# A change to a kernel

A Trainium2 kernel in raw Bass. Each change is traced through the code before it is run; then its result is given, and at the end why.

## The inputs

From the reference program:

~~~python
D_MODEL = 1024
BATCH = 1
SEQ = 256
DEPTH = 2
HEAD_DIM = 64
MIX_WIDTH = D_MODEL
MOBA_HEADS = 6
MLSTM_HEADS = 4
SWA_Q_HEADS = 6
SWA_KV_HEADS = 2
MOBA_WIDTH = MOBA_HEADS * HEAD_DIM
MLSTM_WIDTH = MLSTM_HEADS * HEAD_DIM
SWA_Q_WIDTH = SWA_Q_HEADS * HEAD_DIM
SWA_KV_WIDTH = SWA_KV_HEADS * HEAD_DIM
MOBA_BLOCK = 256
MOBA_TOPK = 3
MOBA_Q_CHUNK = 64
MLSTM_CHUNK = 64
CONV_WIDTH = 4
SWA_WINDOW = 128
ROPE_THETA = 10000.0
D_FF = 4 * D_MODEL
NORM_EPS = 1e-6
IN_SPLITS = (MOBA_WIDTH, MOBA_WIDTH, MOBA_WIDTH, SWA_Q_WIDTH, SWA_KV_WIDTH, SWA_KV_WIDTH, 2 * MLSTM_WIDTH, MLSTM_WIDTH, MLSTM_WIDTH, MLSTM_HEADS, MLSTM_HEADS)
IN_WIDTH = sum(IN_SPLITS)
GRID_W = 64
CTX_LEN = 256
N_Q_HEADS = 8
N_KV_HEADS = 2
GQA_GROUP = N_Q_HEADS // N_KV_HEADS
ATTN_WIDTH = N_Q_HEADS * HEAD_DIM
KV_WIDTH = N_KV_HEADS * HEAD_DIM
CONV_GROUPS = 4
CONV_WIDTH_2 = CONV_GROUPS * 64
CONV_K = 3
FOURIER_GROUPS = 4
FOURIER_GROUP_DIM = 64
N_BRANCHES = 3
D_FF_2 = 4 * D_MODEL
Q_BLOCK = 128
def setup_inputs(seed=0):
    out = dict(first_inputs(seed))
    for name, value in second_inputs(seed + 1).items():
        if name != "x":
            out[name + "_2"] = value
    return out
def setup_inputs(seed=0):
    import zlib
    import numpy as np
    out = dict(_drawn_inputs(seed))
    spreads = {}
    factors = {'conv_b': 4.109,
     'igate_b': 41.654,
     'mlstm_norm': 4.577,
     'moba_q_norm': 8.0,
     'moba_k_norm': 8.0,
     'swa_q_norm': 8.0,
     'swa_k_norm': 8.0,
     'swa_sinks': 3.645,
     'ctx_2': 8.0,
     'c_ctx_2': 3.045,
     'b_mod_2': 4.688,
     'g_norm1_2': 4.441,
     'g_norm2_2': 3.526,
     'g_q_2': 8.0,
     'g_k_2': 8.0}
    for name, (base, spread) in spreads.items():
        noise = np.random.default_rng([zlib.crc32(name.encode()), seed]).standard_normal(out[name].shape)
        drawn = base * np.exp(spread * noise) if base else spread * noise
        out[name] = __import__('jax').numpy.asarray(drawn.astype(out[name].dtype))
    for name, factor in factors.items():
        out[name] = (out[name] * factor).astype(out[name].dtype)
    return out
~~~

## The kernel

This version passes the check below. Parts that the changes do not touch are left out, as marked.

~~~python
from contextlib import ExitStack
from itertools import islice
import numpy as np
import concourse.bass as bass
from concourse import mybir
F32 = mybir.dt.float32
F32R = mybir.dt.float32r
ALU = mybir.AluOpType
ACT = mybir.ActivationFunctionType
AX_X = mybir.AxisListType.X
P = 128
D = 1024
KT = D // P
S = 256
NT = S // P
DEPTH = 2
DH = 64
# ... lines 18 to 34 left out
QH, KVH = 8, 2
RAW_N, HL_N = 6, 4
CW = 2048
SPLIT_LEAD = 3
N1 = 12 + 4 + 32
GR1 = 11
UC1 = 18
# ... lines 42 to 47 stand in the diff
class Slot:
    made = 0
    def __init__(self, c, groups, step=1):
        self.c, self.here, self.step, self.n = c, groups > 0, step, 2 * groups
# ... lines 52 to 69 left out
class Pass:
    def __init__(self, p):
        self.p, self.layer, self.stream = p, (0, 0, 1)[p], (1, 0, 0)[p]
# ... lines 73 to 89 left out
        self.mlp = DEPTH + p
        self.qk = p + mini
        self.att = 16 * p
# ... lines 93 to 99 stand in the diff
MT_BANK = (1, 0, 1)
PASSES = []
for _p in range(3):
# ... lines 103 to 110 left out
        self.q, self.stream = q, 1 if mini else q.stream
# ... lines 112 to 115 left out
K_ID, K_ONE, K_TRI = 0, 128, 256
# ... lines 117 to 122 left out
def shape_constants():
# ... lines 124 to 138 left out
    cols = np.tile(np.arange(64, dtype=np.float32)[:, None] * inv2, (S // 64, 1))
# ... lines 140 to 157 left out
def build(nc, a, out):
    with ExitStack() as ctx:
        at = [16512]
        def sb(name, shape, dt=F32, where=None):
            size = 4 * int(np.prod(shape[1:]))
            offset = at[0] if where is None else where
            if where is None:
                at[0] += (size + 31) // 32 * 32
            return nc.alloc_sbuf_tensor_at(name, shape, dt, offset=offset)
        def sem(name):
            return ctx.enter_context(nc.semaphore(name))
        at_raw = at[0]
        RAW = sb("RAW", [P, RAW_N, CW])
        HI = sb("HI", [P, HL_N, CW], F32R)
        LO = sb("LO", [P, RAW_N, CW], F32R, at_raw)
        X = sb("X", [P, NT, D])
        at_ah = at[0]
        AH = sb("AH", [P, KT, S], F32R)
        AL = sb("AL", [P, KT, S], F32R)
        at_yn = at[0]
# ... lines 178 to 184 left out
        PM = sb("PM", [P, 2, 512])
        at_pt = at[0]
        PTS = sb("PTS", [P, 2, 512])
        CT = sb("CT", [P, K_W])
        PAR = sb("PAR", [P, 256])
        MOD = sb("MOD", [P, DEPTH, 48, 2])
# ... lines 191 to 198 left out
        SSQ = sb("SSQ", [P, 2, NT])
# ... lines 200 to 204 left out
        NB = sb("NB", [P, MOBA_H + SWA_H, 2])
        SUM = sb("SUM", [P, MOBA_H + SWA_H, 2])
# ... lines 207 to 217 left out
        NM2 = sb("NM2", [P, QH, 2])
        SM2 = sb("SM2", [P, QH, 2])
        RN2 = sb("RN2", [P, QH, 2])
# ... lines 221 to 239 left out
        HIDH = sb("HIDH", [P, 2, 4, S], F32R, at_z)
        HIDL = sb("HIDL", [P, 2, 4, S], F32R, at_z + 8192)
        GA = sb("GA", [P, NT, 3 * D], F32, at_z)
        ZN = sb("ZN", [P, NT, 1024], F32, at_z + 24576)
        M2 = sb("M2", [P, NT, D], F32, at_z + 24576)
        A12 = sb("A12", [P, 2, 2, S], F32, at_yn)
        YT = sb("YT", [P, QH // 2, S], F32, at_yn + 4096)
        UB = sb("UB", [P, 3, 2, S], F32, at_pm)
        TM = sb("TM", [P, 2, 512], F32, at_pt)
        DGB = sb("DGB", [P, 8, P], F32, at_z)
        at_end = at[0]
        at[0] = at_scratch
        CTX = sb("CTX", [P, NT, D])
        QK2 = sb("QK2", [P, NT, 12, DH])
        at_qt2 = at[0]
        QT2 = sb("QT2", [P, 4, S])
        KTB = sb("KTB", [P, 2, 2 * S])
        VB = sb("VB", [P, 2 * NT, P])
        GTB = sb("GTB", [P, D], F32, at_qt2)
# ... lines 259 to 264 left out
        IDM = CT[:, K_ID:K_ID + P]
        ONES = CT[:, K_ONE:K_ONE + P]
        TRI = CT[:, K_TRI:K_TRI + P]
        PS = ctx.enter_context(nc.psum_tensor("PS", [P, 8, 512], F32))
# ... lines 269 to 274 left out
        s_used = sem("chunk_used")
        s_gfree = sem("group_evacuated")
        s_ufree = sem("ubank_evacuated")
# ... lines 278 to 344 left out
        s_qc2 = sem("qk2_transposed_copied")
# ... lines 346 to 351 left out
        s_yl = sem("branches_low")
        s_s2 = sem("scores2")
        s_n2 = sem("row_max2")
        s_x2 = sem("exp2_done")
        s_r2 = sem("exp2_sum_inverted")
        s_e2 = sem("probs2_scaled")
        s_ath = sem("attention_high")
        s_atl = sem("attention_low")
        s_t2 = sem("probs2_transposed")
        s_p2 = sem("probs2_copied")
        s_o2 = sem("head2_output")
        s_oe2 = sem("head2_output_copied")
        s_bg = sem("merge_step_done")
        s_mf = sem("merge_bank_free")
# ... lines 366 to 374 left out
        s_gt = sem("gate_rows")
# ... lines 376 to 440 left out
        def scaled_by(e):
            return norm_scale(e.q, 0, e.stream)
# ... lines 443 to 451 stand in the diff
        @block.sync
        def _(sp):
            sp.dma_start(X[:, :, :], a["x"][0].rearrange("(t p) d -> p t d", p=P)).then_inc(s_xin, 16)
            def load(c, src, kt, n):
                if c >= RAW_N:
                    sp.wait_ge(s_used, c - RAW_N + 1 + HL_N)
                if c == 1:
                    sp.wait_ge(s_cst, 16 * N_CONST)
                dst = RAW[:, c % RAW_N, 0:kt * n].rearrange("p (a n) -> p a n", a=kt)
                sp.dma_start(dst, src).then_inc(s_raw[c % RAW_N], 16)
            n_row = [0]
            def rows(dst, src):
                sp.dma_start(dst, src.partition_broadcast(P)).then_inc(s_row, 16)
# ... lines 465 to 515 left out
        def _(act):
            def cast(dst, src):
                return nc.scalar.copy(dst, src)
# ... lines 519 to 555 left out
            def sum_squares(src, free=None, m=NO_SLOT, junk=YN):
                for half in range(2):
# ... lines 558 to 561 left out
                    cols = slice(512 * half, 512 * half + 512)
                    for t in range(NT):
                        out = YN[:, t, cols] if junk is YN else junk[:, 2 * (NT * half + t):2 * (NT * half + t) + 2, :]
                        last = nc.scalar.activation(out, src[:, t, cols], ACT.Square, scale=D ** -0.5,
                                                    accum_out=SSQ[:, half, t:t + 1])
                last.then_inc(s_ss, 1)
            def high(n, scale=None, shift=None, steps=range(4)):
                for s in steps:
                    act.wait_ge(s_tp, n + s - steps[0] + 1)
                    dst = AH[:, 2 * s:2 * s + 2, :].rearrange("p a n -> p (a n)")
# ... lines 572 to 624 left out
            for l in range(DEPTH):
                L = LAYERS[l]
# ... lines 627 to 683 left out
                def exps(pair):
                    for h in (2 * pair, 2 * pair + 1):
                        act.wait_ge(s_nb, h0 + h + 1)
                        nc.scalar.activation(PM[:, h % 2, 0:128], PM[:, h % 2, 0:128], ACT.Exp, scale=ISC,
                                             bias=NB[:, h, 0:1], accum_out=SUM[:, h, 0:1])
                        nc.scalar.activation(PM[:, h % 2, 128:384], PM[:, h % 2, 128:384], ACT.Exp, scale=ISC,
                                             bias=NB[:, h, 1:2], accum_out=SUM[:, h, 1:2]).then_inc(s_e, 1)
# ... lines 691 to 708 left out
                act.wait_ge(s_gfree, g0 + 8)
# ... lines 710 to 716 left out
                act.wait_ge(s_gfree, g0 + 9)
# ... lines 718 to 723 left out
                cast(QK[:, :, NQK + 1, :], QK[:, :, NQK - 2, :]).then_inc(s_qsw, 1)
# ... lines 725 to 737 left out
                nc.scalar.activation(SKE[:, :, :], SKE[:, :, :], ACT.Exp).then_inc(s_sko, 1)
# ... lines 739 to 747 left out
                act.wait_ge(s_used, L.c_o + 2 + 1 + HL_N)
                high(4 * t0 + 8, gain, steps=(0, 1))
                ahead(L.c_o + 3)
                act.wait_ge(s_used, L.c_o + 3 + 1 + HL_N)
# ... lines 752 to 761 stand in the diff
                    last = nc.scalar.activation(dg[:, k, :], IDM, ACT.Identity,
                                                scale=MOD[:, q.layer, M_GT[n] + k, q.stream:q.stream + 1])
                last.then_inc(s_dgb, 1)
            def gate_rows(n, banks, factor):
                act.wait_ge(s_gt, n + 1)
                for j in range(2):
                    last = nc.scalar.activation(GTB[:, 512 * j:512 * j + 512], PS[:, banks[j], :], ACT.Identity,
                                                scale=factor)
                last.then_inc(s_gtc, 1)
# ... lines 771 to 786 left out
            def tile_squares(q, t, R):
                for half in range(2):
                    act.wait_ge(s_mx, 4 * q.p + 2 * t + half + 1)
                    cols = slice(512 * half, 512 * half + 512)
                    last = nc.scalar.activation(YN[:, t, cols], R[:, t, cols], ACT.Square, scale=D ** -0.5,
                                                accum_out=SSQ[:, half, t:t + 1])
# ... lines 793 to 798 stand in the diff
                    copy_group(0, q.c - 1, ZN[:, :, N_K:1024], 256)
                    act.wait_ge(s_gfree, q.g + 2)
                    cast(VB[:, 2:4, :], ZN[:, :, N_V:1024])
# ... lines 802 to 809 left out
                if q.mini:
                    act.wait_ge(s_qk2, q.qk)
                    cast(QK2[:, :, 10, :], QK2[:, :, 9, :])
                    cast(QK2[:, :, 11, :], QK2[:, :, 8, :]).then_inc(s_qw2, 1)
                rows_out(q.m_in, q.mod_banks)
                qt0 = 3 * q.p + (1 if q.mini else 0)
                for k in range(19):
                    ahead(q.ck(k))
                    if MOD_K < k <= MOD_K + q.m_o.n and k % 2:
                        j = (k - MOD_K) // 2 - 1
                        act.wait_ge(s_used, q.m_o.at(2 * j + 1) + 1 + HL_N)
                        cast(ROWS[:, j % 2, :], PS[:, 3, :]).then_inc(s_mrow, 1)
                    if k == 18:
                        act.wait_ge(s_yc, q.p + 1)
                        act.wait_ge(s_fyc, q.p + 1)
                        act.wait_ge(s_used, q.ck(17) + 1 + HL_N)
                        cast(AH[:, 0:2, :], YC[:, :, :])
                        cast(AH[:, 2:4, :], YF[:, :, :]).then_inc(s_yh, 1)
                    if k == 0 and not q.mini:
                        act.wait_ge(s_gfree, q.g + 2)
                    if k < 3:
# ... lines 831 to 837 stand in the diff
                        copy_group(1, q.ck(k), ZN[:, :, N_Q:N_K], 512)
                    if k == 6:
                        copy_group(0, q.ck(k), ZN[:, :, N_K:1024], 256)
                        act.wait_ge(s_gfree, g0 + 3 + 2)
                        nc.scalar.activation(QK2[:, :, 0:10, :].rearrange("p t h d -> p t (h d)"), ZN[:, :, N_Q:N_V],
                                             ACT.Square).then_inc(s_sq2, 1)
                        cast(VB[:, 2 * q.stream:2 * q.stream + 2, :], ZN[:, :, N_V:1024])
                        act.wait_ge(s_fa, q.p + 1)
                        for j in range(2):
                            last = cast(A12[:, j, :, :].rearrange("p a n -> p (a n)"), PS[:, 6 + j, :])
                        last.then_inc(s_fac, 1)
# ... lines 849 to 860 stand in the diff
                        cast(QK2[:, :, 11, :], QK2[:, :, 8, :]).then_inc(s_qw2, 1)
                        for j in range(2):
# ... lines 863 to 892 stand in the diff
                gate_rows(2 * q.p, (4, 5), 0.5)
                ahead(q.ck(20))
                merged_high(q, 0)
                ahead(q.ck(21))
                ahead(q.ck(22))
                ahead(q.c_o)
# ... lines 899 to 910 left out
            for half in range(2):
                act.wait_ge(s_gfree, LP.g + GR2 - 1 + half + 2)
                cols = slice(512 * half, 512 * half + 512)
                act.dma_start(out[0].rearrange("(t p) d -> p t d", p=P)[:, :, cols], X[:, :, cols]).then_inc(s_out, 16)
            act.wait_ge(s_out, 32)
        @block.vector
        def _(dve):
# ... lines 918 to 922 left out
            tt, ts, stt = nc.vector.tensor_tensor, nc.vector.tensor_scalar, nc.vector.scalar_tensor_tensor
# ... lines 924 to 934 left out
            def norm(n, m, src):
                dve.wait_ge(s_ss, n + 1)
                stt(MS[:, 0:2], SSQ[:, 0, :], EPS, SSQ[:, 1, :], ALU.add, ALU.add).then_inc(s_ms, 1)
# ... lines 938 to 965 left out
            def add_group(c, half, res=X, gate=None, g=None, var=None):
                dve.wait_ge(s_used, c + 1 + HL_N)
                cols = slice(512 * half, 512 * half + 512)
# ... lines 969 to 1041 left out
            for l in range(DEPTH):
                L = LAYERS[l]
# ... lines 1044 to 1231 left out
                for j in range(4):
                    g = L.m_o.g + j
                    tt(MOD[:, g // 12, 4 * (g % 12):4 * (g % 12) + 4, :],
                       PS[:, 3, 8 * j:8 * j + 8].rearrange("p (c s) -> p c s", s=2),
                       PAR[:, 128 + 48 * (g // 12) + 4 * (g % 12):132 + 48 * (g // 12) + 4 * (g % 12)].unsqueeze(2)
                       .to_broadcast((P, 4, 2)), ALU.add).then_inc(s_modc, 1)
# ... lines 1238 to 1251 left out
            def head_squares(q, n, h1):
# ... lines 1253 to 1256 left out
                ts(MS[:, 0:w], MS[:, 0:w], 1.0 / DH, EPS, ALU.mult, ALU.add).then_inc(s_ms, 1)
            def head_norm(q, m, h1, signal):
# ... lines 1259 to 1266 left out
                        last = tt(h, h, GQ2[:, q.layer:q.layer + 1, i:i + 1, :].to_broadcast((P, NT, a2 - a1, DH)),
                                  ALU.mult)
# ... lines 1269 to 1276 stand in the diff
                ga = GA[:, t, D * b + 512 * half:D * b + 512 * half + 512]
                dst = M2[:, t, cols] if b == 0 else TM[:, n % 2, :]
                stt(dst, ga, 1.0, PS[:, q.step(t, n) % 4, :], ALU.add, ALU.mult).then_inc(s_mf, 1)
                if b:
                    dve.wait_ge(s_mf, q.step(t, n) + 1)
                    last = tt(M2[:, t, cols], M2[:, t, cols], TM[:, n % 2, :], ALU.add)
                    if n == 5:
                        last.then_inc(s_m2, 1)
                    else:
                        link(last)
            def output_step(q, t, half, R):
                if t == 0:
                    dve.wait_ge(s_bg, 10 * q.p + 8 + half + 1)
                else:
                    dve.wait_ge(s_used, q.c_o + 2 * half + 1 + 1 + HL_N)
                cols = slice(512 * half, 512 * half + 512)
                n = q.step(t, 6 + half)
                tt(TM[:, half, :], PS[:, n % 4, :], GTB[:, cols], ALU.mult).then_inc(s_mf, 1)
                dve.wait_ge(s_mf, n + 1)
                tt(R[:, t, cols], TM[:, half, :], R[:, t, cols], ALU.add).then_inc(s_mx, 1)
            def merged_low(q, t):
                for b in range(2):
                    part = slice(4 * b, 4 * b + 4), slice(128 * t, 128 * t + 128)
                    dve.wait_ge(s_th, q.tile(0, t, b) + 1)
                    tt(AL[:, part[0], part[1]], PS[:, 6 + b, :].rearrange("p (a n) -> p a n", a=4),
                       AH[:, part[0], part[1]].bitcast(F32), ALU.subtract).then_inc(s_tl, 1)
            def normed_low(q, t, scale, shift):
# ... lines 1304 to 1313 left out
            def tile_norm(q, t, R):
                dve.wait_ge(s_ms2, 2 * q.p + t + 1)
                stt(MS[:, t:t + 1], SSQ[:, 0, t:t + 1], EPS, SSQ[:, 1, t:t + 1], ALU.add, ALU.add).then_inc(s_ms, 1)
                dve.wait_ge(s_rs, q.pow + 2 + t + 1)
# ... lines 1318 to 1323 stand in the diff
                    spare(q.m_in, 0)
                    head_squares(q, q.qk - 1, 8)
                    head_norm(q, q.pow, 8, True)
                    spare(q.m_in, 1)
                    low(q.t, *norm_scale(q, 0, q.stream))
# ... lines 1329 to 1331 left out
                for k in range(19):
# ... lines 1333 to 1341 left out
                    if k == 18:
                        dve.wait_ge(s_yh, q.p + 1)
                        tt(AL[:, 0:2, :], YC[:, :, :], AH[:, 0:2, :].bitcast(F32), ALU.subtract)
                        tt(AL[:, 2:4, :], YF[:, :, :], AH[:, 2:4, :].bitcast(F32), ALU.subtract).then_inc(s_yl, 1)
                    if k == 3:
                        dve.wait_ge(s_ufree, q.u + 3 + 2)
# ... lines 1348 to 1362 left out
                    if k == 8 and q.stream == 0:
                        qk = QK2[:, :, 0:10, :]
# ... lines 1365 to 1368 left out
                        tt(z[:, :, :, 0:32], qk[:, :, :, 32:64], b, ALU.mult)
                        link(tt(z[:, :, :, 32:64], qk[:, :, :, 0:32], b, ALU.mult))
                        q2 = qk.rearrange("p t h (a d) -> p t (h a) d", a=2)
# ... lines 1372 to 1411 stand in the diff
                merged_low(q, 1)
                dve.wait_ge(s_gtc, 2 * q.p + 1)
# ... lines 1414 to 1429 left out
        def _(pe):
# ... lines 1431 to 1433 left out
            nc.tensor.transpose(PS[:, 7, 0:108], PR1[0:108, :], IDM[0:108, 0:108]).then_inc(s_par, 1)
            pe.wait_ge(s_parc, 1)
            def transposes(source, n, src, steps=range(4), m=NO_SLOT, banks=(4, 5), first=0, free=0):
                if m.here:
                    for j in range(3):
                        if free and j != 1:
                            pe.wait_ge(s_gfree, free - (j == 0))
# ... lines 1441 to 1453 left out
            def residual_turned(free, n, steps):
                pe.wait_ge(s_gfree, free)
# ... lines 1456 to 1535 left out
            def half_group(c, pair, h, n=512, ts=None):
                tokens_out(c, 2 * pair, 4, n, AH[:, 4 * h:4 * h + 4, :], AL[:, 4 * h:4 * h + 4, :], h == 0, h == 1,
                           ts, 4 * h)
# ... lines 1539 to 1582 left out
            for l in range(DEPTH):
                L = LAYERS[l]
# ... lines 1585 to 1758 left out
                half_group(L.c_o + 2, 1, 0)
                residual_turned(g0 + 10, 4 * t0 + 8, (0, 1))
                half_group(L.c_o + 3, 1, 1)
# ... lines 1762 to 1768 stand in the diff
                                                       QK2[:, t, h + 2 * k:h + 2 * k + 2, :].rearrange("p h d -> p (h d)"),
                                                       IDM)
                    last.then_inc(s_qt2, 1)
            def gate_rows(n, banks):
                pe.wait_ge(s_dgb, n + 1)
                dg = DGB if n % 2 else DGA
                for j in range(2):
                    last = mm(PS[:, banks[j], :], ONES, dg[:, 4 * j:4 * j + 4, :].rearrange("p k n -> p (k n)"),
                              start=True, stop=True)
                last.then_inc(s_gt, 1)
            def merge_tile(q, t, n):
                b, half = divmod(n, 2)
                c, kt = q.ck((19, 19, 20, 20, 21, 22)[n]), 2 if b < 2 else 4
                arrived(c)
                hi, lo = slot(c, kt, D if b < 2 else 512)
                step = q.step(t, n)
                if step % 16 >= 4:
                    pe.wait_ge(s_mf, step - 4 + 1)
                elif step % 16 == 0:
                    pe.wait_ge(s_gfree, q.g + 9 + 2)
                elif step % 16 == 2:
                    pe.wait_ge(s_oe2, 4 * q.p + 4 + 1)
                elif step % 16 == 3:
                    pe.wait_ge(s_modc, q.m_o.g + q.m_o.groups)
                cols = slice(512 * half, 512 * half + 512) if b < 2 else slice(0, 512)
                for j in range(kt):
                    th, tl = (w[:, 2 * b + j, 128 * t:128 * t + 128] for w in (AH, AL))
                    o = PS[:, step % 4, :]
                    mm(o, th, hi[:, j, cols], start=j == 0, stop=False)
                    mm(o, th, lo[:, j, cols], start=False, stop=False)
                    last = mm(o, tl, hi[:, j, cols], start=False, stop=j == kt - 1)
                last.then_inc(s_used if t and n in (1, 3, 4, 5) else s_bg, 1)
            def output_tile(q, t, half, h):
                c = q.c_o + 2 * half + h
                arrived(c)
                hi, lo = slot(c, 4, 512)
                step = q.step(t, 6 + half)
                if h == 0:
                    pe.wait_ge(s_mf, step - 4 + 1)
                if half == 0:
                    pe.wait_ge(s_tl, q.tile(0, t, h) + 1)
                for j in range(4):
                    th, tl = (w[:, 4 * h + j, 128 * t:128 * t + 128] for w in (AH, AL))
                    o = PS[:, step % 4, :]
                    mm(o, th, hi[:, j, :], start=h == 0 and j == 0, stop=False)
                    mm(o, th, lo[:, j, :], start=False, stop=False)
                    last = mm(o, tl, hi[:, j, :], start=False, stop=h == 1 and j == 3)
                if t:
                    last.then_inc(s_used, 1)
                elif h:
                    last.then_inc(s_bg, 1)
            def tile_transposes(q, stage, t, src):
                for b in range(2):
                    if stage or t:
                        pe.wait_ge(s_tl, q.tile(stage, t, b) - 2 + 1)
                    for j in range(4):
                        last = nc.tensor.transpose(PS[:, 6 + b, 128 * j:128 * j + 128],
                                                   src[:, t, 512 * b + 128 * j:512 * b + 128 * j + 128], IDM)
                    last.then_inc(s_tt, 1)
# ... lines 1828 to 1833 stand in the diff
                ts = q.t
                if q.mini:
                    transposes(q.src, q.t, YN, m=q.m_in, banks=q.mod_banks, free=g0 + 2)
                elif q.m_in.here:
                    for j in range(q.m_in.n):
                        pe.wait_ge(s_gfree, g0 + 1 + j // 2)
                        mod_chunk(q.m_in, j, q.mod_banks)
                for k in range(3):
                    pe.wait_ge(s_ufree, q.u + k + 1)
                    features_out(c0 + k, 4 + (q.u + k) % 2, AH, AL, None if k else ts)
                    if k == 0 and q.mini:
                        pe.wait_ge(s_qw2, q.qk)
# ... lines 1846 to 1850 left out
                pe.wait_ge(s_gfree, g0 + 1)
                tokens_out(c0 + 3, 0, KT, 256, AH, AL, True, True)
                pe.wait_ge(s_gfree, g0 + 2)
                for h in range(2):
                    half_group(c0 + 4 + h, 1, h)
                pe.wait_ge(s_gfree, g0 + 3)
                tokens_out(c0 + 6, 0, KT, 256, AH, AL, True, True)
                for f in range(2):
                    for b in range(2):
                        for t in range(NT):
                            tab = CT[:, K_CL + 2 * S * f + S * t:K_CL + 2 * S * f + S * t + S]
                            last = mm(PS[:, 6 + f, 256 * b:256 * b + 256], ZN[:, t, N_F + 128 * b:N_F + 128 * b + 128],
                                      tab, start=t == 0, stop=t == NT - 1)
# ... lines 1864 to 1871 stand in the diff
                        mod_column(j % 2, 3)
                    if k == 7:
# ... lines 1874 to 1877 left out
                                          A12[:, f, b, :], start=f == 0, stop=f == 1)
                        last.then_inc(s_fy, 1)
# ... lines 1880 to 1940 stand in the diff
                tile_transposes(q, 0, 1, M2)
                for h in range(2):
# ... lines 1943 to 1949 left out
                if q.m_mlp.here:
                    pe.wait_ge(s_mf, 16 * q.p + 13)
# ... lines 1952 to 1955 left out
                pe.wait_ge(s_mf, 16 * q.p + 16)
# ... lines 1957 to 1981 left out
~~~

## The check

Each version is built for the chip and then run in the instruction-level simulator with its race detector on. The run must end, and the outputs must be finite and agree with the reference within bounds. A version can fail by a data race, a semaphore race, a deadlock, NaN or inf, wrong values, a read of memory that it has not written, or a refusal by the build. The simulator fills memory that was never written with NaN and refuses most reads of bytes that still belong to an earlier tile.

## Change 1, to the kernel above

~~~diff
--- before.py
+++ after.py
@@ -42,6 +42,7 @@
 SRC1 = 4
 GR2 = 11
 MOD_K = 11
+GATE_EVACS = (3, 3, 4, 6, 7, 8)
 UC2 = 19
 N_F, N_Q, N_K, N_V = 0, 256, 768, 896
 M_SH, M_SC, M_GT = (0, 24), (8, 32), (16, 40)
@@ -93,7 +94,7 @@
     def ck(self, k):
         return self.c_in + k + min(max(k - MOD_K, 0), self.m_o.n)
     def step(self, t, n):
-        return 16 * self.p + (6 * t + n if n < 6 else 6 + 2 * t + n)
+        return 16 * self.p + (4 * t + n if n < 4 else 4 + 2 * t + n if n < 6 else 6 + 2 * t + n)
     def tile(self, stage, t, b):
         return 8 * self.p + 4 * stage + 2 * t + b
 QT_BANK = (0, 1, 0, 0, 1, 0)
@@ -443,9 +444,8 @@
         def norm_scale(q, n, stream):
             return (lambda k: SCL[:, q.layer, n, k, stream:stream + 1],
                     lambda k: MOD[:, q.layer, M_SH[n] + k, stream:stream + 1])
-        UNITS = (0, 4, 6, 8, 10, 12, 14, 16, 20)
-        def units(k):
-            return range(*UNITS[k - 11:k - 9]) if k >= 11 else ()
+        def pair_of(k):
+            return 2 * (k - 11)
         def head_tile(v):
             return 2 * (v // 4) + v % 2, v % 4 // 2
         block = ctx.enter_context(nc.Block())
@@ -752,10 +752,10 @@
                 high(4 * t0 + 10, gain, steps=(2, 3))
                 sum_squares(X, junk=QKT)
                 mlp(l, L.c_mlp, u0 + 2)
-            def keys_out(qk, j, ctx):
+            def keys_out(qk, j, ctx, bank):
                 act.wait_ge(s_qt2, j + 1)
                 cast(KTB[:, :, S * ctx:S * ctx + S],
-                     PS[:, 6, :].rearrange("p (a n) -> p a n", a=2)).then_inc(s_qc2, 1)
+                     PS[:, bank, :].rearrange("p (a n) -> p a n", a=2)).then_inc(s_qc2, 1)
             def gate_diagonals(q, n, dg):
                 act.wait_ge(s_modc, 12 * q.layer + 6 * n + 6)
                 for k in range(8):
@@ -793,6 +793,24 @@
                 last.then_inc(s_ms2, 1)
             for q in PASSES:
                 c0, g0, R = q.c_in, q.g, CTX if q.stream else X
+                n = 256 if q.stream else 512
+                def pair(v0):
+                    for v in (v0, v0 + 1):
+                        h, t = head_tile(v)
+                        act.wait_ge(s_n2, q.att + v + 1)
+                        act.wait_ge(s_t2, q.att + v + 1)
+                        nc.scalar.activation(PM[:, v % 2, 0:n], PS[:, 4 + v % 2, 0:n], ACT.Exp,
+                                             bias=NM2[:, h, t:t + 1], accum_out=SM2[:, h, t:t + 1]).then_inc(s_x2, 1)
+                    for v in (v0, v0 + 1):
+                        h, t = head_tile(v)
+                        act.wait_ge(s_r2, q.att + v + 1)
+                        nc.scalar.activation(PM[:, v % 2, 0:n], PM[:, v % 2, 0:n], ACT.Identity,
+                                             scale=RN2[:, h, t:t + 1]).then_inc(s_e2, 1)
+                    if v0 >= 4 and v0 % 4 == 2:
+                        heads_out2((v0 - 4) // 4)
+                def heads_out2(m):
+                    act.wait_ge(s_o2, 8 * q.p + 2 * m + 2 + 1)
+                    cast(YT[:, m, :], PS[:, 2, 0:S]).then_inc(s_oe2, 1)
                 if q.mini:
                     ahead(q.c - 1)
                     sum_squares(X, q.g - 1 + 2)
@@ -831,7 +849,7 @@
                         act.wait_ge(s_used, q.ck(k) + 1 + HL_N)
                         cast(UB[:, k, :, :].rearrange("p a n -> p (a n)"), PS[:, 4 + (q.u + k) % 2, :]).then_inc(s_ufree, 1)
                     if k == 0 and q.mini:
-                        keys_out(q.qk - 1, 3 * (q.qk - 1), 1)
+                        keys_out(q.qk - 1, 3 * (q.qk - 1), 1, 6)
                     if k == 3:
                         copy_group(0, q.ck(k), ZN[:, :, N_F:N_Q], 256)
                     if k == 5:
@@ -849,12 +867,6 @@
                     if k == 7:
                         act.wait_ge(s_fy, q.p + 1)
                         cast(YF[:, :, :].rearrange("p a n -> p (a n)"), PS[:, 6, :]).then_inc(s_fyc, 1)
-                    if k >= 8 and k % 2 == 0:
-                        j = k // 2 - 4
-                        act.wait_ge(s_used, q.ck(k) + 1 + HL_N)
-                        for t in range(NT):
-                            last = nc.scalar.activation(GA[:, t, 512 * j:512 * j + 512], PS[:, t, :], ACT.Tanh, scale=0.5)
-                        last.then_inc(s_gfree, 1)
                     if k == 10:
                         act.wait_ge(s_qk2, q.qk + 1)
                         cast(QK2[:, :, 10, :], QK2[:, :, 9, :])
@@ -863,30 +875,20 @@
                             act.wait_ge(s_qt2, qt0 + j + 1)
                             cast(QT2[:, 2 * j:2 * j + 2, :].rearrange("p a n -> p (a n)"),
                                  PS[:, 6 + j, :]).then_inc(s_qc2, 1)
-                        keys_out(q.qk, qt0 + 2, q.stream)
-                    n = 256 if q.stream else 512
-                    for v0 in units(k)[::2]:
-                        for v in (v0, v0 + 1):
-                            if v < 16:
-                                h, t = head_tile(v)
-                                act.wait_ge(s_n2, q.att + v + 1)
-                                act.wait_ge(s_t2, q.att + v + 1)
-                                nc.scalar.activation(PM[:, v % 2, 0:n], PS[:, 4 + v % 2, 0:n], ACT.Exp,
-                                                     bias=NM2[:, h, t:t + 1],
-                                                     accum_out=SM2[:, h, t:t + 1]).then_inc(s_x2, 1)
-                        for v in (v0, v0 + 1):
-                            if v < 16:
-                                h, t = head_tile(v)
-                                act.wait_ge(s_r2, q.att + v + 1)
-                                nc.scalar.activation(PM[:, v % 2, 0:n], PM[:, v % 2, 0:n], ACT.Identity,
-                                                     scale=RN2[:, h, t:t + 1]).then_inc(s_e2, 1)
-                        if v0 >= 4 and v0 % 4 == 2:
-                            m = (v0 - 4) // 4
-                            act.wait_ge(s_o2, 8 * q.p + 2 * m + 2 + 1)
-                            cast(YT[:, m, :], PS[:, 2, 0:S]).then_inc(s_oe2, 1)
+                        keys_out(q.qk, qt0 + 2, q.stream, 5)
+                    if k >= 8 and k % 2 == 0:
+                        j = k // 2 - 4
+                        act.wait_ge(s_used, q.ck(k) + 1 + HL_N)
+                        for t in range(NT):
+                            last = nc.scalar.activation(GA[:, t, 512 * j:512 * j + 512],
+                                                        PS[:, t + (2 if k == 10 else 0), :], ACT.Tanh, scale=0.5)
+                        last.then_inc(s_gfree, 1)
+                    if k >= 11:
+                        pair(pair_of(k))
                     if MOD_K <= k < MOD_K + q.m_o.n:
                         ahead(q.m_o.at(k - MOD_K))
                 ahead(q.ck(19))
+                heads_out2(3)
                 act.wait_ge(s_oe2, 4 * q.p + 4 + 1)
                 cast(AH[:, 4:8, :], YT[:, :, :]).then_inc(s_ath, 1)
                 gate_diagonals(q, 0, DGA)
@@ -1269,8 +1271,8 @@
                 last.then_inc(s_qk2, 1) if signal else link(last)
             def merge_step(q, t, n):
                 b, half = divmod(n, 2)
-                if t == 0 or n < 1 or n == 2:
-                    dve.wait_ge(s_bg, 10 * q.p + (n if t == 0 else 6 + n // 2) + 1)
+                if t == 0 or n in (0, 2):
+                    dve.wait_ge(s_bg, 10 * q.p + ((n if n < 4 else n + 2) if t == 0 else 4 + n // 2) + 1)
                 else:
                     dve.wait_ge(s_used, q.ck((19, 19, 20, 20, 21, 22)[n]) + 1 + HL_N)
                 cols = slice(512 * half, 512 * half + 512)
@@ -1318,6 +1320,23 @@
                 ts(YN[:, t, :], R[:, t, :], RS[:, t:t + 1], None, ALU.mult).then_inc(s_nt, 1)
             for q in PASSES:
                 c0, g0, R = q.c_in, q.g, CTX if q.stream else X
+                n = 256 if q.stream else 512
+                def pair(v0):
+                    for v in (v0, v0 + 1):
+                        h, t = head_tile(v)
+                        dve.wait_ge(s_s2, q.att + v + 1)
+                        nc.vector.tensor_reduce(NM2[:, h, t:t + 1], PS[:, 4 + v % 2, 0:n], AX_X, ALU.max,
+                                                negate=True).then_inc(s_n2, 1)
+                    for v in (v0, v0 + 1):
+                        h, t = head_tile(v)
+                        dve.wait_ge(s_x2, q.att + v + 1 + 2)
+                        nc.vector.reciprocal(RN2[:, h, t:t + 1], SM2[:, h, t:t + 1]).then_inc(s_r2, 1)
+                        if v >= 2:
+                            turned_out(v - 2)
+                def turned_out(v):
+                    dve.wait_ge(s_t2, q.att + v + 1 + 2)
+                    dve.wait_ge(s_o2, 8 * q.p + v // 2 + 1)
+                    nc.vector.tensor_copy(PTS[:, v % 2, 0:n], PS[:, 6 + v % 2, 0:n]).then_inc(s_p2, 1)
                 if q.mini:
                     ahead(q.c - 1)
                     norm(q.norm, q.pow - 1, R)
@@ -1372,40 +1391,26 @@
                         link(tt(q2, q2, cos.to_broadcast((P, NT, 20, 32)), ALU.mult))
                         tt(qk[:, :, :, 0:32], qk[:, :, :, 0:32], z[:, :, :, 0:32], ALU.subtract)
                         tt(qk[:, :, :, 32:64], qk[:, :, :, 32:64], z[:, :, :, 32:64], ALU.add).then_inc(s_qk2, 1)
-                    n = 256 if q.stream else 512
-                    for v0 in units(k)[::2]:
-                        for v in (v0, v0 + 1):
-                            if v < 16:
-                                h, t = head_tile(v)
-                                dve.wait_ge(s_s2, q.att + v + 1)
-                                nc.vector.tensor_reduce(NM2[:, h, t:t + 1], PS[:, 4 + v % 2, 0:n], AX_X, ALU.max,
-                                                        negate=True).then_inc(s_n2, 1)
-                        for v in (v0, v0 + 1):
-                            if v < 16:
-                                h, t = head_tile(v)
-                                dve.wait_ge(s_x2, q.att + v + 1 + 2)
-                                nc.vector.reciprocal(RN2[:, h, t:t + 1], SM2[:, h, t:t + 1]).then_inc(s_r2, 1)
-                            if 2 <= v < 18:
-                                dve.wait_ge(s_t2, q.att + v - 2 + 1 + 2)
-                                dve.wait_ge(s_o2, 8 * q.p + (v - 2) // 2 + 1)
-                                nc.vector.tensor_copy(PTS[:, v % 2, 0:n], PS[:, 6 + v % 2, 0:n]).then_inc(s_p2, 1)
+                    if k >= 11:
+                        pair(pair_of(k))
                     if MOD_K <= k < MOD_K + q.m_o.n:
                         ahead(q.m_o.at(k - MOD_K))
                 ahead(q.ck(19))
-                merge_step(q, 0, 0)
-                merge_step(q, 0, 1)
+                for v in (14, 15):
+                    turned_out(v)
+                for m in range(4):
+                    merge_step(q, 0, m)
+                merge_step(q, 1, 0)
                 dve.wait_ge(s_ath, q.p + 1)
                 tt(AL[:, 4:8, :], YT[:, :, :], AH[:, 4:8, :].bitcast(F32), ALU.subtract).then_inc(s_atl, 1)
-                for n in range(2, 6):
-                    merge_step(q, 0, n)
-                merge_step(q, 1, 0)
-                merge_step(q, 1, 1)
+                for m in range(1, 4):
+                    merge_step(q, 1, m)
                 ahead(q.ck(20))
-                merge_step(q, 1, 2)
-                merge_step(q, 1, 3)
-                merged_low(q, 0)
+                merge_step(q, 0, 4)
+                merge_step(q, 0, 5)
                 ahead(q.ck(21))
                 merge_step(q, 1, 4)
+                merged_low(q, 0)
                 merge_step(q, 1, 5)
                 ahead(q.ck(22))
                 ahead(q.c_o)
@@ -1762,7 +1767,7 @@
                 mlp(l, L.c_mlp, u0 + 2, NO_SLOT, 4 * t0 + 8, g0 + 11)
             def turn_heads(n, steps):
                 for j, (h, bank) in enumerate(steps):
-                    pe.wait_ge(s_qc2, n + j + (2 if len(steps) == 1 or j == 2 else 1))
+                    pe.wait_ge(s_qc2, n + (2 if len(steps) == 1 else j + 1 if j < 2 else 2))
                     for k in range(2):
                         for t in range(NT):
                             last = nc.tensor.transpose(PS[:, bank, 256 * k + 128 * t:256 * k + 128 * t + 128],
@@ -1828,6 +1833,34 @@
             for q in PASSES:
                 c0, g0 = q.c_in, q.g
                 qt0 = 3 * q.p + (1 if q.mini else 0)
+                n = 256 if q.stream else 512
+                def scores2(v0):
+                    for v in (v0, v0 + 1):
+                        pe.wait_ge(s_x2, q.att + v + 1)
+                    for v in (v0, v0 + 1):
+                        h, t = head_tile(v)
+                        r = 64 * (h % 2)
+                        mm(PS[:, 4 + v % 2, 0:n], QT2[r:r + 64, h // 2, 128 * t:128 * t + 128],
+                           KTB[r:r + 64, 0 if h // 4 == h % 2 else 1, 2 * S - n if q.stream else 0:2 * S],
+                           start=True, stop=True).then_inc(s_s2, 1)
+                def turn2(v0):
+                    for v in (v0, v0 + 1):
+                        pe.wait_ge(s_e2, q.att + v + 1)
+                        pe.wait_ge(s_p2, q.att + v + 1)
+                        for j in range(n // 128):
+                            last = nc.tensor.transpose(PS[:, 6 + v % 2, 128 * j:128 * j + 128],
+                                                       PM[:, v % 2, 128 * j:128 * j + 128], IDM)
+                        last.then_inc(s_t2, 1)
+                def values2(v0):
+                    m, t = divmod(v0 // 2, 2)
+                    pe.wait_ge(s_p2, q.att + v0 + 2 + 2)
+                    pe.wait_ge(s_oe2, 4 * q.p + m + 1)
+                    for j in range(n // 128):
+                        for e in range(2):
+                            last = mm(PS[DH * e:DH * e + DH, 2, 128 * t:128 * t + 128],
+                                      VB[:, j + 2 * q.stream, DH * (m // 2):DH * (m // 2) + DH],
+                                      PTS[:, e, 128 * j:128 * j + 128], start=j == 0, stop=j == n // 128 - 1)
+                    last.then_inc(s_o2, 1)
                 if q.mini:
                     pe.wait_ge(s_gfree, g0 - 1 + 1)
                     tokens_out(q.c - 1, 0, KT, 256, AH, AL, True, True, q.t - 4)
@@ -1864,8 +1897,8 @@
                 last.then_inc(s_fa, 1)
                 for k in range(7, 19):
                     if k % 2:
-                        pe.wait_ge(s_gfree, g0 + 3 + (k - 7) // 2 + 2)
-                    half_group(q.ck(k), 0, (k - 7) % 2)
+                        pe.wait_ge(s_gfree, g0 + GATE_EVACS[(k - 7) // 2] + 2)
+                    half_group(q.ck(k), 1 if k in (9, 10) else 0, (k - 7) % 2)
                     if MOD_K < k <= MOD_K + q.m_o.n and k % 2:
                         j = (k - MOD_K) // 2 - 1
                         pe.wait_ge(s_mrow, q.m_o.g + j + 1)
@@ -1880,61 +1913,42 @@
                     if k == 10:
                         pe.wait_ge(s_qw2, q.qk + 1)
                         pe.wait_ge(s_fyc, q.p + 1)
-                        turn_heads(qt0, ((0, 6), (4, 7), (8, 6)))
+                        pe.wait_ge(s_ufree, q.u + 3 + 2)
+                        turn_heads(qt0, ((0, 6), (4, 7), (8, 5)))
+                    if k == 11:
                         pe.wait_ge(s_qc2, qt0 + 3 + 2)
-                    n = 256 if q.stream else 512
-                    for v0 in units(k)[::2]:
-                        if v0 == 18:
-                            pe.wait_ge(s_yl, q.p + 1)
-                            merge_tile(q, 0, 0)
-                            merge_tile(q, 0, 1)
-                        for v in (v0, v0 + 1):
-                            if v < 16:
-                                pe.wait_ge(s_x2, q.att + v + 1)
-                        for v in (v0, v0 + 1):
-                            if v < 16:
-                                h, t = head_tile(v)
-                                r = 64 * (h % 2)
-                                mm(PS[:, 4 + v % 2, 0:n], QT2[r:r + 64, h // 2, 128 * t:128 * t + 128],
-                                   KTB[r:r + 64, 0 if h // 4 == h % 2 else 1, 2 * S - n if q.stream else 0:2 * S],
-                                   start=True, stop=True).then_inc(s_s2, 1)
-                        for v in (v0, v0 + 1):
-                            if 2 <= v < 18:
-                                pe.wait_ge(s_e2, q.att + v - 2 + 1)
-                                pe.wait_ge(s_p2, q.att + v - 2 + 1)
-                                for j in range(n // 128):
-                                    last = nc.tensor.transpose(PS[:, 6 + v % 2, 128 * j:128 * j + 128],
-                                                               PM[:, v % 2, 128 * j:128 * j + 128], IDM)
-                                last.then_inc(s_t2, 1)
+                    if k >= 11:
+                        v0 = pair_of(k)
+                        scores2(v0)
+                        if v0 >= 2:
+                            turn2(v0 - 2)
                         if v0 >= 4:
-                            m, t = divmod((v0 - 4) // 2, 2)
-                            pe.wait_ge(s_p2, q.att + v0 - 4 + 2 + 2)
-                            pe.wait_ge(s_oe2, 4 * q.p + m + 1)
-                            for j in range(n // 128):
-                                for e in range(2):
-                                    last = mm(PS[DH * e:DH * e + DH, 2, 128 * t:128 * t + 128],
-                                              VB[:, j + 2 * q.stream, DH * (m // 2):DH * (m // 2) + DH],
-                                              PTS[:, e, 128 * j:128 * j + 128], start=j == 0, stop=j == n // 128 - 1)
-                            last.then_inc(s_o2, 1)
+                            values2(v0 - 4)
                     if MOD_K <= k < MOD_K + q.m_o.n:
                         j = k - MOD_K
                         if j == 0:
-                            pe.wait_ge(s_gfree, g0 + 2 + 2)
+                            pe.wait_ge(s_gfree, g0 + 5 + 2)
                         elif j % 2 == 0:
                             pe.wait_ge(s_modc, q.m_o.g + j // 2)
                         mod_chunk(q.m_o, j, (3, 3, 3))
-                for n in (2, 3):
-                    merge_tile(q, 0, n)
+                pe.wait_ge(s_yl, q.p + 1)
+                merge_tile(q, 0, 0)
+                merge_tile(q, 0, 1)
+                turn2(14)
+                values2(12)
+                merge_tile(q, 0, 2)
+                merge_tile(q, 0, 3)
+                values2(14)
+                for m in range(4):
+                    merge_tile(q, 1, m)
+                gate_rows(2 * q.p, (4, 5))
                 pe.wait_ge(s_atl, q.p + 1)
-                for n in range(4, 6):
-                    merge_tile(q, 0, n)
-                gate_rows(2 * q.p, (4, 5))
-                for n in range(4):
-                    merge_tile(q, 1, n)
+                for m in (4, 5):
+                    merge_tile(q, 0, m)
+                merge_tile(q, 1, 4)
                 pe.wait_ge(s_m2, 2 * q.p + 1)
                 tile_transposes(q, 0, 0, M2)
-                for n in range(4, 6):
-                    merge_tile(q, 1, n)
+                merge_tile(q, 1, 5)
                 for h in range(2):
                     output_tile(q, 0, 0, h)
                 pe.wait_ge(s_m2, 2 * q.p + 2)
~~~

### Trace

1. Hunks in order.
- `GATE_EVACS`: new table, counts of `s_gfree`.
- `step`: new numbering of merge tiles, so new banks `step % 4` and new `s_mf` values.
- `pair_of` replaces `units`.
- `keys_out`: takes the PSUM bank (6 for the mini case, 5 otherwise).
- ACT `pair` and `heads_out2`: PM, banks 4/5, YT from bank 2; `s_n2`, `s_t2`, `s_x2`, `s_r2`, `s_e2`, `s_o2`, `s_oe2`.
- ACT loop: gate Tanh moved behind the head copies, banks 2/3 at k == 10; `heads_out2(3)` after the loop.
- DVE `merge_step`: `s_bg` counts.
- DVE `pair` and `turned_out`: PTS, banks 6/7, `s_p2`.
- DVE tail: new merge order.
- PE `turn_heads`: `s_qc2` counts.
- PE `scores2`, `turn2`, `values2`: banks 4/5, 6/7, 2.
- PE loop: gate groups 9/10 on pair 1, keys in bank 5, mod chunk wait.
- PE tail: merges, `turn2(14)`, `values2(12)`, `values2(14)` interleaved.

2. Numbering. `step` gives t=0 n=0..3 → 0..3, t=1 n=0..3 → 4..7, (0,4),(0,5) → 8,9, (1,4),(1,5) → 10,11, and outputs 12..15. PE issues tiles in this order and DVE evacuates in this order, so `s_mf` counts agree.

3. `s_bg`. PE increments it for (0,0),(0,1),(0,2),(0,3),(1,0),(1,2),(0,4),(0,5), values 1..8. `(n if n < 4 else n + 2)` plus 1 gives 1..4, 7, 8; `4 + n // 2` plus 1 gives 5 and 6. The outputs wait for 9 and 10. All match. `s_used` fires for chunks 19, 20, 21, 22 in order at (1,1),(1,3),(1,4),(1,5), the tiles whose DVE steps wait on it.

4. Gate banks. Waits of the form `g0 + X + 2` mean X evacuations of this pass are done: k = 3, 5, 6, 8, 10, 12, 14, 16, 18 give 1..9. Group 7/8 (banks 0,1) needs 3. Group 9/10 (banks 2,3) follows the group of chunks 4/5, evacuation 2; the wait for 3 covers it. Group 11/12 needs group 7/8 gone: 4. Then 6, 7, 8. The table is (3, 3, 4, 6, 7, 8), exact. ACT reads `t + 2` at k == 10, matching pair 1.

5. Could `mod_chunk` in bank 3 hit the k == 10 gate? `pe.wait_ge(s_gfree, g0 + 5 + 2)` requires that Tanh finished. Could `values2(0)` in bank 2 at k = 13 hit it? The k = 13 wait is for 6 evacuations, which includes it.

6. Keys in bank 5. The last features there are evacuated under `s_ufree`; `pe.wait_ge(s_ufree, q.u + 3 + 2)` demands all three. The third turn no longer needs a bank-6 copy. Bank 6 itself is covered by `s_fyc`, incremented later on ACT than the mini key copy. Scores in bank 5 start after `s_qc2 >= qt0 + 3 + 2`, all three copies.

7. Attention, first trips. k = 11: PE `scores2(0)`; DVE maxima 0,1; ACT exps 0,1, then scaling. k = 12: `scores2(2)`, `turn2(0)`; DVE `pair(2)` takes out turns 0 and 1. k = 13: `scores2(4)`, `turn2(2)`, `values2(0)`; its `s_p2` wait is met by turns 0,1. DVE `turned_out(2)` waits `s_o2 >= 8p + 1 + 1`, one finished values call above the preset. No cycle here.

8. Presets. In pass 0 `values2(0)` waits `s_oe2 >= 1` before any head copy exists, and `turned_out(0)` waits `s_o2 >= 1` before any values call. The lines that preset them are left out; both semaphores must carry an initial count, and the formulas fit exactly 1: `4 * q.p + m + 1` is m copies of this pass, and `8 * q.p + 2 * m + 2 + 1` is 2m+2 values calls.

9. Middle and last trips. At v0 = 6 PE runs `values2(2)`, the fourth-last unit behind; ACT `heads_out2(0)` needs two values calls, met. v0 = 10 gives `heads_out2(1)`, v0 = 14 gives `heads_out2(2)` after `values2(10)`, six calls. After the loop `s_oe2 = 4p + 1 + 3 = 4p + 4` and `s_o2 = 8p + 1 + 6 = 8p + 7`.

10. PE tail. `merge_tile(q, 0, 0)` waits for nine gate evacuations, met by ACT at k = 18. `merge_tile(q, 0, 1)` goes to bank 1. `turn2(14)` needs scaled rows 14,15 from ACT `pair(14)`, and `turned_out(12)`, `(13)` from DVE `pair(14)`; met. `values2(12)` needs turns 12,13 copied (met) and `s_oe2 >= 4p + 3 + 1 = 4p + 4` (met by `heads_out2(2)`). `s_o2` becomes 8p + 8.

11. Next comes `merge_tile(q, 0, 2)`. Its step is 16p + 2, so it executes `elif step % 16 == 2: pe.wait_ge(s_oe2, 4 * q.p + 4 + 1)`. That is 4p + 5; the count stands at 4p + 4. Who supplies the last one? ACT `heads_out2(3)`, after `ahead(q.ck(19))`. It waits `s_o2 >= 8p + 2 * 3 + 2 + 1 = 8p + 9`. The count is 8p + 8. The missing increment belongs to `values2(14)`, which stands in the PE queue after `merge_tile(q, 0, 2)` and `merge_tile(q, 0, 3)`.

12. Can another engine break this? `s_oe2` is incremented in the printed code only by `heads_out2`, and `s_o2` only by `values2`. DVE proceeds through `turned_out(14)`, `(15)`: the latter's `s_o2 >= 8p + 8` is met. It then does steps (0,0),(0,1) and stops at `s_bg >= 10p + 3`, needing PE. In the old order every values call preceded `merge_tile(q, 0, 2)`. PE waits on ACT and ACT waits on PE, in pass 0 already.

13. Second place: `TM` lies at `at_pt`, the bytes of PTS. DVE `merge_step(q, 0, 2)` writes `TM[:, 0, :]` after `s_bg` count 3, while `values2(14)` would read `PTS[:, 0, ...]` only later on PE. This would be an overwrite if the wait in step 11 let the tile through, but it is never reached.

14. Weighing. The gate table, `s_bg` counts, key bank and `turn_heads` counts all hold. The cycle PE `s_oe2 >= 5` → ACT `s_o2 >= 9` → PE `values2(14)` behind the blocked tile is certain on every schedule in pass 0, and comes before the PTS overwrite. The only reservation is the unseen presets, which the formulas put at 1. The forecast is a deadlock.

Verdict before the run: it deadlocks (chance of passing: 3 in 100).

### Result

The version deadlocked.

~~~text
DeadlockException: Deadlock detected!
simulate(): machine quiescent with 43 timeline(s) still parked — deadlock:
  core 0 I-10774: parked on SemWait { wait: SyncWait { sync_type: semaphore, id: 199, ant_name: Some("head2_output_copied"), wait_mode: sem_ge_imm, wait_value: Some(5), wait_reg: None }, receive_overhead_ns: 29 }
  core 0 I-1874: parked on SemWait { wait: SyncWait { sync_type: semaphore, id: 198, ant_name: Some("head2_output"), wait_mode: sem_ge_imm, wait_value: Some(9), wait_reg: None }, receive_overhead_ns: 8 }
[cut]
~~~

## Trying a fix

Step 11 found it. I-10774, `head2_output_copied` at 5, is the PE wait of `merge_tile(q, 0, 2)`; I-1874, `head2_output` at 9, is ACT's in `heads_out2(3)`. `values2(14)` must precede that tile, which also settles step 13's PTS overwrite.

~~~diff
--- before.py
+++ after.py
@@ -1937,7 +1937,7 @@
                 turn2(14)
                 values2(12)
+                values2(14)
                 merge_tile(q, 0, 2)
                 merge_tile(q, 0, 3)
-                values2(14)
                 for m in range(4):
                     merge_tile(q, 1, m)
~~~

`values2(12)` lets DVE finish `turned_out(15)`, so `values2(14)` raises `s_o2` to 9, `heads_out2(3)` raises `s_oe2` to 5, and the tile passes. `TM` is then written only after PTS is read. Merge order and the `s_bg` and `s_mf` counts stay. The remaining risk is a second fault in the left-out lines, such as the presets or `ahead`, that the deadlock hid. Chance of passing: 88 in 100.

The patched version passed the check.

The pass confirms that the moved call breaks the cycle; no chip ran the patched version. The patch cures the fault. Two things in the code require that `values2(14)` precede that tile: bank 2, which `PS[:, step % 4, :]` gives to step 2, and the bytes that `TM` shares with PTS. Another bank would remove the need for the tile's `s_oe2` wait, but would not by itself free the order: `merge_step(q, 0, 2)` could then write `TM[:, 0, :]` before `values2(14)` has read PTS. It gives up placing tiles (0, 2) and (0, 3) between the two values calls, an order in which tile (0, 2) could never start; the rest of the change stays. `merge_tile(q, 0, 1)` could stand between the two values calls, untested.

## Why change 1 failed

The deciding rule comes from the code: an engine's wait cannot depend on an increment queued behind it on the same engine, even by way of another engine. Before the change, all values calls stood ahead of the tile of step 2, so its wait for the last head copy protected bank 2 and could be met.

A chip would hang as well: the cycle lies in semaphore waits in program order, and the Trainium skill's guide "Debugging Trainium Hangs" names unsatisfiable waits as a cause.

The trace in hindsight. The forecast of a deadlock was right. Step 11 decided it, with steps 9 and 10 supplying the counts; its formulas at p = 0 give the message's values, so the first pass hangs. Step 8 rested on left-out lines for the initial counts; the printed wait values agree with 1, though the message does not print the counts themselves. Step 13 named a second hazard, `TM` over the PTS bytes at `at_pt`, which the failing run never reached. The patched version does not have it: `merge_tile(q, 0, 2)`, which releases the first write of `TM`, follows `values2(14)` in the PE queue.

To carry over. When matmul work that waits on a bank's evacuation is moved ahead of the last writer of that bank on the same queue, trace the awaited count back through the other engine and check that no needed increment is queued behind the wait. Check the scratch aliases of the moved consumers too.
